# A change to a kernel

A Trainium2 kernel in Tile. Each change is traced through the code before it is run; then its result is given, and at the end why.

## The inputs

From the reference program:

~~~python
D_MODEL = 1024
BATCH = 1
SEQ = 512
DEPTH = 1
DEC_BATCH = 1
DEC_SEQ = 1024
PAST_LEN = 128
D_POOL = D_MODEL // 2
D_RWKV = D_MODEL - D_POOL
POOL_WINDOWS = (2, 4, 8, 16)
N_POOL_GROUPS = len(POOL_WINDOWS)
POOL_GROUP = D_POOL // N_POOL_GROUPS
HEAD_DIM = 64
N_HEADS = D_RWKV // HEAD_DIM
R_DECAY = 64
R_AAA = 64
R_GATE = 160
N_DIR = 2
D_FF = 2816
P_RWKV = 3 * D_RWKV + N_DIR * R_DECAY + N_DIR * R_AAA + R_GATE
P_IN = D_POOL + P_RWKV
N_MOD = 9
RMS_EPS = 1e-6
GN_EPS = 64e-5
L2_EPS = 1e-12
kernel_name = "hybrid_pool_rwkv7_macaron_encoder"
_drawn_inputs = setup_inputs
def setup_inputs(seed: int = 0) -> dict:
    key = jax.random.key(seed)
    ks = iter(jax.random.split(key, 48))
    f32 = jnp.float32
    nrm = lambda shape, scale: scale * jax.random.normal(next(ks), shape, f32)
    L, D, F = DEPTH, D_MODEL, D_FF
    return {
        "x_prompt": nrm((BATCH, SEQ, D), 1.0),
        "x_sample": nrm((DEC_BATCH, DEC_SEQ, D), 1.0),
        "c_prompt": nrm((BATCH, D), 1.0),
        "c_sample": nrm((DEC_BATCH, D), 1.0),
        "ada_w": nrm((L, D, N_MOD * D), 0.5 * D ** -0.5),
        "ada_b": nrm((L, N_MOD * D), 0.01),
        "n1_pre": 1.0 + nrm((L, D), 0.05),
        "n1_post": 1.0 + nrm((L, D), 0.05),
        "f1_w1": nrm((L, D, F), D ** -0.5),
        "f1_w3": nrm((L, D, F), D ** -0.5),
        "f1_w2": nrm((L, F, D), F ** -0.5),
        "nm_pre": 1.0 + nrm((L, D), 0.05),
        "nm_post": 1.0 + nrm((L, D), 0.05),
        "w_in": nrm((L, D, P_IN), D ** -0.5),
        "shift_mu": jax.random.uniform(next(ks), (L, P_RWKV), f32),
        "pool_w": nrm((L, N_POOL_GROUPS, POOL_GROUP, POOL_GROUP), POOL_GROUP ** -0.5),
        "pool_scale": 1.0 + nrm((L, D_POOL), 0.1),
        "w0": -1.0 + nrm((L, N_DIR, D_RWKV), 0.5),
        "w2": nrm((L, N_DIR, R_DECAY, D_RWKV), R_DECAY ** -0.5),
        "a0": nrm((L, N_DIR, D_RWKV), 0.5),
        "a2": nrm((L, N_DIR, R_AAA, D_RWKV), 0.5 * R_AAA ** -0.5),
        "g2": nrm((L, R_GATE, D_RWKV), R_GATE ** -0.5),
        "k_k": 0.85 + nrm((L, D_RWKV), 0.05),
        "k_a": 1.0 + nrm((L, D_RWKV), 0.05),
        "r_k": nrm((L, D_RWKV), 0.5),
        "lnx_g": 1.0 + nrm((L, D_RWKV), 0.05),
        "lnx_b": nrm((L, D_RWKV), 0.01),
        "w_out": nrm((L, D, D), D ** -0.5),
        "n2_pre": 1.0 + nrm((L, D), 0.05),
        "n2_post": 1.0 + nrm((L, D), 0.05),
        "f2_w1": nrm((L, D, F), D ** -0.5),
        "f2_w3": nrm((L, D, F), D ** -0.5),
        "f2_w2": nrm((L, F, D), F ** -0.5),
    }
def setup_inputs(seed=0):
    import zlib
    import numpy as np
    out = dict(_drawn_inputs(seed))
    spreads = {}
    factors = {'ada_b': 4.013,
     'n1_pre': 4.813,
     'n1_post': 6.992,
     'nm_pre': 2.693,
     'nm_post': 3.946,
     'pool_scale': 13.205,
     'w2': 3.737,
     'k_k': 64.0,
     'k_a': 4.307,
     'lnx_g': 64.0,
     'lnx_b': 64.0,
     'n2_pre': 5.64,
     'n2_post': 7.981,
     'w0': 6.266}
    for name, (base, spread) in spreads.items():
        noise = np.random.default_rng([zlib.crc32(name.encode()), seed]).standard_normal(out[name].shape)
        drawn = base * np.exp(spread * noise) if base else spread * noise
        out[name] = __import__('jax').numpy.asarray(drawn.astype(out[name].dtype))
    for name, factor in factors.items():
        out[name] = (out[name] * factor).astype(out[name].dtype)
    return out
~~~

## The kernel

This version passes the check below. Parts that the changes do not touch are left out, as marked.

~~~python
import math
from contextlib import ExitStack
import concourse.bass as bass
import concourse.tile as tile
from concourse import mybir
from concourse.masks import make_identity
from concourse._compat import with_exitstack
F32 = mybir.dt.float32
F32R = mybir.dt.float32r
I32 = mybir.dt.int32
AF = mybir.ActivationFunctionType
ALU = mybir.AluOpType
PSUM = bass.MemoryType.PSUM
DRAM = bass.MemoryType.DRAM
P = 128
D = 1024
KT = D // P
DFF = 2816
NF = DFF // P
TB = 512
L = 64
NC = TB // L
DECAY_C = math.exp(-0.5)
# ... lines 24 to 26 left out
WINDOWS = (2, 4, 8, 16)
# ... lines 28 to 34 left out
def encoder_kernel(ctx, tc, x_prompt, x_sample, c_prompt, c_sample, ada_w, ada_b, n1_pre, n1_post,
# ... lines 36 to 39 left out
    V, S, G, T = nc.vector, nc.scalar, nc.gpsimd, nc.tensor
# ... lines 41 to 46 left out
    mp = ctx.enter_context(tc.tile_pool(name="main", bufs=1))
# ... lines 48 to 56 left out
    def mt(shape, tag, bufs, dt=F32, pool=None):
        return (pool or mp).tile(shape, dt, name=nm(tag), tag=tag, bufs=bufs)
    def pt(shape, tag, bufs, pool=None):
        return (pool or pm).tile(shape, F32, name=nm(tag), tag=tag, bufs=bufs)
    class Proc:
        def __init__(self, gen, prio):
            self.gen, self.prio, self.ready, self.cond = gen, prio, 0.0, None
# ... lines 64 to 91 left out
    def has(*k):
        return lambda: all(x in flags for x in k)
# ... lines 94 to 114 left out
        G.affine_select(out=mask[64 * half:64 * half + 64, 0, :], in_=mask[64 * half:64 * half + 64, 0, :],
                        pattern=[[1, L]], compare_op=ALU.is_gt, fill=0.0, base=0, channel_multiplier=-1)
        G.affine_select(out=mask[64 * half:64 * half + 64, 1, :], in_=mask[64 * half:64 * half + 64, 1, :],
                        pattern=[[1, L]], compare_op=ALU.is_ge, fill=0.0, base=0, channel_multiplier=-1)
# ... lines 119 to 123 left out
    for gi, w in enumerate(WINDOWS):
# ... lines 125 to 174 left out
        V.tensor_scalar(muh, mu, 0.5, None, op0=ALU.mult)
        V.tensor_scalar(w0h, vB[:, 20:36], 0.5, None, op0=ALU.mult)
        V.tensor_scalar(kah, kav, 0.5, None, op0=ALU.mult)
# ... lines 178 to 181 left out
    coef = ct([P, 9, KT, 2], name="coef")
    def ada_finish(g):
# ... lines 184 to 187 left out
        post = lambda o, m, i, c: V.scalar_tensor_tensor(coef[:, o], m, c, vec(i), ALU.mult, ALU.mult)
# ... lines 189 to 203 left out
    def ada_gen(pool, groups, lag, hook=None):
        items = [(g, kt) for g in groups for kt in range(KT)]
        tiles = {}
        def load(i):
            if i < len(items):
                g, kt = items[i]
                n = 2048 if g < 4 else 1024
                t = mt([P, 2048], "ada", 3, pool=pool)
                nc.sync.dma_start(t[:, 0:n], ada_w[0, kt * P:(kt + 1) * P, g * 2048:g * 2048 + n])
                tiles[i] = t
# ... lines 214 to 216 left out
        for i, (g, kt) in enumerate(items):
# ... lines 218 to 228 left out
            if kt == KT - 1:
                if mr is None:
                    mr = mt([P, TB], "modrow", 1, pool=pool)
                    G.memset(mr, 0.0)
                for j in range(nch):
                    S.activation(mr[32 * j:32 * j + 2, :], po[32 * j:32 * j + 2, :], AF.Copy)
# ... lines 235 to 238 left out
                msl = slice(16 * g, 16 * g + 4 * nch)
# ... lines 240 to 245 left out
        flags.add(("ada", groups[-1]))
    class WStream:
        def __init__(self, items):
            self.items, self.raw, self.out = items, {}, {}
# ... lines 250 to 290 stand in the diff
    zcols += [("p", j, j * P) for j in range(4)]
    NAHEAD = 5
    def z_order(ahead):
        o = [("z", c, [0]) for c in range(ahead)] + [("z", c, [1]) for c in range(ahead)]
        for c in range(ahead, len(zcols)):
            if c == max(ahead, 4):
                o.append(("g",))
# ... lines 298 to 306 stand in the diff
    def take(k):
        yield lambda: k not in held
        held.add(k)
    def give(k):
        held.remove(k)
    def rsqrt(x, n, tag="ry", bufs=2):
        t = mt([P, 16], "rt", 2)
        y = mt([P, 16], tag, bufs)
        V.tensor_scalar(t[:, 0:n].bitcast(I32), x.bitcast(I32), 1, None, op0=ALU.logical_shift_right)
        V.tensor_scalar(y[:, 0:n].bitcast(I32), t[:, 0:n].bitcast(I32), -1, 0x5F3759DF, op0=ALU.mult, op1=ALU.add)
        for _ in range(4):
            V.scalar_tensor_tensor(t[:, 0:n], y[:, 0:n], -0.5, x, ALU.mult, ALU.mult)
            V.tensor_tensor(t[:, 0:n], t[:, 0:n], y[:, 0:n], ALU.mult)
# ... lines 320 to 336 stand in the diff
            ms = mt([P, 16], "ms", 2)
            V.tensor_scalar(ms[:, 0:4], pr[:, 0:4], 1.0 / D, RMS_EPS, op0=ALU.mult, op1=ALU.add)
            self.r = rsqrt(ms[:, 0:4], 4, "rstat", 6)
    def bcast(r):
# ... lines 341 to 343 left out
        rb = mt([P, TB], "rb", 1)
        S.activation(rb, pb, AF.Copy)
        return rb
    NB = 3
    GROUP = (1, 1, 0)
    xs = [dt_([KT, P, TB], "xs") for _ in range(NB)]
# ... lines 350 to 355 stand in the diff
        nc.sync.dma_start(t, src[kt])
        return t
    def xget_of(src):
        nxt = {0: xload(src, 0)}
        def get(kt):
            if kt + 1 < KT:
                nxt[kt + 1] = xload(src, kt + 1)
            return nxt.pop(kt)
        return get
    def h_tiles(key, pool=None):
        hbuf[key] = (mt([P, KT, TB], "hh", 1, F32R, pool), mt([P, KT, TB], "hl", 1, F32R, pool))
        return hbuf[key]
    def prenorm(key, stat, xget, ci, g, pool=None, fast=False):
        yield from take("norm")
        rb = bcast(stat)
        yield 440, 1500
# ... lines 372 to 384 stand in the diff
        acc = mt([P, TB], "xacc", 1, pool=pool)
        def load(tt):
            xt = mt([P, D], "xst", 2, pool=pool)
            nc.sync.dma_start(xt, XIN[b][tt * P:(tt + 1) * P, :])
            return xt
        nxt = load(0)
        yield 0, 6000
        for tt in range(4):
            xt, nxt = nxt, (load(tt + 1) if tt < 3 else None)
            tsl = slice(tt * P, (tt + 1) * P)
            for hf in range(2):
                px = pt([P, TB], "sM", 2, pool=ps)
                for k4 in range(4):
                    kt = hf * 4 + k4
                    tr(px[:, k4 * P:(k4 + 1) * P], xt[:, kt * P:(kt + 1) * P], ident)
                if keep is not None:
                    xo = keep[:, hf * 4:hf * 4 + 4, tsl]
                else:
# ... lines 403 to 409 stand in the diff
                    V.tensor_tensor(acc[:, tsl], sq[:, 0, :], sq[:, 1, :], ALU.add)
                else:
                    V.tensor_tensor(sq[:, 0, :], sq[:, 0, :], sq[:, 1, :], ALU.add)
                    V.tensor_tensor(acc[:, tsl], acc[:, tsl], sq[:, 0, :], ALU.add)
                yield 440, 1500
        sq = Sumsq()
        sq.acc = acc
        sq.finish()
        stats[("x1", b)] = sq.r
        yield 20, 2000
        flags.add(("x1", b))
    def mm3(out, w, h, sl, first, last):
        (wh, wl), (hh, hl) = w, h
        mm(out, wh[:, sl], hh, start=first, stop=False)
        mm(out, wh[:, sl], hl, start=False, stop=False)
# ... lines 425 to 431 stand in the diff
        yield from take("norm")
        sq.finish()
        yield 20, 2200
        rb = bcast(sq.r)
        yield 440, 1300
        sq2 = Sumsq()
        xget = xget_of(xs[b])
        for kt in range(KT):
            xk = xget(kt)
            V.tensor_tensor(y[:, kt, :], y[:, kt, :], rb, ALU.mult)
            V.scalar_tensor_tensor(y[:, kt, :], y[:, kt, :], coef[:, ci, kt, g:g + 1], xk, ALU.mult, ALU.add)
            if not last:
                nc.sync.dma_start(xs[b][kt], y[:, kt, :])
                sq2.add(y[:, kt, :])
                yield 0, 1900
            else:
                yield 0, 1400
# ... lines 449 to 455 stand in the diff
        if last:
            pass
        else:
            yield 0, 1500
# ... lines 460 to 462 left out
        give("acc")
        give("norm")
        flags.add((stage, b))
    def ffn_gen(b, which, key, on_h_free=None, ypool=None):
        yield has(key)
        yield lambda: not zq and "zfin" not in held
        hh, hl = hbuf[key]
        y = None
# ... lines 471 to 481 stand in the diff
            S.activation(gh, s, AF.Copy)
            V.tensor_tensor(gl, s, gh.bitcast(F32), ALU.subtract)
            gt[f] = (gh, gl)
        sq = Sumsq()
        def yacc(c):
# ... lines 487 to 497 stand in the diff
                    S.activation(y[:, d, :], py, AF.Copy)
                else:
                    V.tensor_tensor(y[:, d, :], y[:, d, :], py, ALU.add)
                if c == NF // 2 - 1:
                    sq.add(y[:, d, :])
                yield 1300, 0
            del gt[2 * c], gt[2 * c + 1]
        NCH = NF // 2
        for c in range(NCH):
            yield from uv(2 * c)
            if c and c < NCH - 1:
                yield from yacc(c - 1)
            yield from uv(2 * c + 1)
        if on_h_free:
            on_h_free()
        yield from yacc(NCH - 2)
        yield from take("acc")
        yield from yacc(NCH - 1)
        ybuf[(which, b)] = y
        spawn(post_gen(b, "x%d" % (2 if which == 1 else 4), y, sq, 2 if which == 1 else 8, last=(which == 2)), 1)
    GT = (TB, 2 * TB)
    zs = [{k: dt_([n, P, GT[g]], f"z{k}{g}") for k, n in
           (("r", 4), ("k", 4), ("v", 4), ("kk", 4), ("w", 1), ("a", 1), ("g", 4))} for g in range(2)]
# ... lines 521 to 525 left out
    def z_finish(g, blocks, kind, j, zt, zw_, gt):
        TT = GT[g]
# ... lines 528 to 530 left out
        if kind == "p":
            w_ = WINDOWS[j]
# ... lines 533 to 540 left out
            V.tensor_tensor(cur[:, PAD:PAD + w_ // 2], cur[:, PAD:PAD + w_ // 2], edge[:, j, 0, 0:w_ // 2], ALU.mult)
            if w_ > 2:
                e = w_ // 2 - 1
                V.tensor_tensor(cur[:, PAD + TT - e:PAD + TT], cur[:, PAD + TT - e:PAD + TT],
                                edge[:, j, 1, 0:e], ALU.mult)
            V.scalar_tensor_tensor(mid, cur[:, PAD:PAD + TT], 1.0 / w_, mid, ALU.mult, ALU.subtract)
            yield 0, 2500
# ... lines 548 to 554 stand in the diff
            return
        if kind == "gw":
            for jj in range(4):
                for i, b in enumerate(blocks):
                    pg = pt([P, TB], "y", 2)
                    sl = slice(jj * P, (jj + 1) * P)
# ... lines 561 to 567 stand in the diff
            return
        mi = {"r": j, "k": 4 + j, "v": 8 + j, "w": 12, "a": 13, "g": 14}.get(kind)
        zo = zw_("zout")
        out = zo[:, 0:TT]
        pr = slice(96, 128) if kind == "g2" else slice(0, P)
# ... lines 573 to 576 left out
        S.activation(out[pr], mid[pr], AF.Copy, scale=mcol1)
# ... lines 578 to 580 left out
        if kind == "w":
            S.activation(out, out, AF.Tanh)
            nc.sync.dma_start(Z["w"][0], out)
        if kind in ("g", "g2"):
            S.activation(out[pr], out[pr], AF.Tanh, scale=0.5)
# ... lines 586 to 588 left out
        if kind == "k":
            kr = zw_("zsum")[:, 0:TT]
            S.activation(kr, out, AF.Copy, scale=kkv[:, j:j + 1])
            sq = zw_("zsq")
# ... lines 593 to 597 left out
            ss = mt([P, 16], "ms", 2)
# ... lines 599 to 612 left out
    def zfin_gen(g):
        while True:
# ... lines 615 to 622 left out
            yield from f
            zq.pop(0)
            held.discard("zfin")
    def z_gen(g, order, blocks, keys, zp, on_h_free=None):
        TT = GT[g]
        tags = z_tags(zp)
        zw_ = lambda tag: mt([P, TT + 2 * PAD], *tags[tag], pool=zp)
# ... lines 630 to 632 left out
        last = len(order) - 1
        for oi, x in enumerate(order):
            if x[0] != "z":
                gt["w"] = mt([P, KT, TB], "y", 1)
                nc.sync.dma_start(gt["w"][:, 0, :], g2[0, 0:P, :])
                nc.sync.dma_start(gt["w"][96:128, 1, :], g2[0, P:P + 32, :])
                nc.sync.dma_start(gt["w"][:, 2, :].rearrange("p (g f) -> p g f", g=4), pool_w[0].rearrange("g c d -> c g d"))
                zq.append(z_finish(g, blocks, "gw", 0, None, zw_, gt))
                continue
            kind, j, c0 = zcols[x[1]]
# ... lines 643 to 649 stand in the diff
                G.memset(zt[:, 0:PAD], 0.0)
                G.memset(zt[:, PAD + TT:TT + 2 * PAD], 0.0)
            zt = raw[x[1]]
            for i in todo:
                yield has(keys[i])
                pz = pt([P, TB], "u" if (x[1] + i) % 2 == 0 else "v", 1)
                yield from dense(pz, w, hbuf[keys[i]])
                S.activation(zt[:, PAD + i * TB:PAD + (i + 1) * TB], pz, AF.Copy)
            if oi == last and on_h_free:
                on_h_free()
            if todo[-1] == len(blocks) - 1:
                zq.append(z_finish(g, blocks, kind, j, zt, zw_, gt))
        zq.append(None)
    class ScanBufs:
        def __init__(self, sp):
            self.sp = sp
            f = lambda shape, n: sp.tile(shape, F32, name=nm(n), tag=n, bufs=1)
            self.AR = f([P, 2, 2, 4, 2, L], "AR")
            self.BKt = f([P, 2, 2, 4, P], "BKt")
            self.UV = f([P, 2, 2, 4, 2, L], "UV")
            self.MM = f([P, 32, 2, L], "MM")
# ... lines 671 to 677 stand in the diff
            self.yT, self.bq = {}, {}
    GL = 4 * L
    def st_(sb, shape, tag, bufs=1):
        return sb.sp.tile(shape, F32, name=nm(tag), tag=tag, bufs=bufs)
    def cview(ap):
        a = [list(x) for x in ap.ap]
        s_, n_ = a[-1]
        return bass.AP(tensor=ap.tensor, offset=ap.offset, ap=a[:-1] + [[s_ * L, n_ // L], [s_, L]])
    def scan_prep(sb, g):
# ... lines 687 to 693 stand in the diff
        def load(n):
            if n >= len(groups):
                return None
            p, hf, gi = groups[n]
            ld = {}
            t = 2 * hf + gi
            toks = [slice(b * GL, (b + 1) * GL) for b in (t, nblk - 1 - t)]
            ld["wa"] = st_(sb, [P, 2, GL], "in_wa")
            for i, k_ in enumerate(("w", "a")):
                for d in range(2):
                    nc.sync.dma_start(ld["wa"][64 * d:64 * d + 64, i, :], Z[k_][0][64 * d:64 * d + 64, toks[d]])
            for k_ in ("k", "kk", "r"):
                ld[k_] = st_(sb, [P, 2, GL], "in_" + k_)
                for d in range(2):
                    nc.sync.dma_start(ld[k_][:, d, :], Z[k_][p][:, toks[d]])
            ld["vp"] = st_(sb, [P, 2, L + GL], "vp")
            G.memset(ld["vp"][:, :, 0:L], 0.0)
            nc.sync.dma_start(ld["vp"][:, 0, L:], Z["v"][p][:, toks[0]])
            ld["vin"] = st_(sb, [P, GL], "vin")
            nc.sync.dma_start(ld["vin"], Z["v"][p][:, toks[1]])
            return ld
        yield has(("z", g))
        ld = load(0)
        yield 0, 4000
        flat = lambda x: x.rearrange("p d l -> p (d l)")
# ... lines 719 to 728 stand in the diff
            fs = slice(p * P, (p + 1) * P)
            sg = st_(sb, [P, 2, GL], "sg")
            ta = st_(sb, [P, 2, GL], "ta")
            for i, (dst, wt, o) in enumerate(((sg, w2s, 0), (ta, a2s, 8))):
                for d in range(2):
                    rows = slice(64 * d, 64 * d + 64)
                    pl = pt([P, TB], "sM", 2, pool=ps)
                    mm(pl[:, 0:GL], wt[rows, fs], ld["wa"][rows, i, :])
                    S.activation(dst[:, d, :], pl[:, 0:GL], AF.Tanh,
                                 bias=w0h[:, o + 4 * d + p:o + 4 * d + p + 1], scale=0.5)
                yield 860, 1000
            cs = st_(sb, [P, 2, GL], "cs")
            V.tensor_scalar(sg, sg, 0.5, 0.5, op0=ALU.mult, op1=ALU.add)
            for d in range(2):
                V.tensor_tensor_scan(rd[d](cs[:, d, :]), rst[:, 0:GL], rd[d](sg[:, d, :]), 0.0, ALU.mult, ALU.add)
            kd = ld["wa"]
            G.tensor_scalar(kd, ta, kah[:, p:p + 1], kam[:, p:p + 1], op0=ALU.mult, op1=ALU.add)
# ... lines 746 to 751 stand in the diff
            BK = st_(sb, [P, 4, 2, L], "BK")
            def bk(d):
                V.scalar_tensor_tensor(BK[:, :, 0, :], cview(rd[d](ta[:, d, :])), 0.5, cview(rd[d](pinv[:, d, :])),
                                       ALU.mult, ALU.mult)
                V.tensor_tensor(BK[:, :, 1, :], cview(rd[d](kd[:, d, :])), cview(rd[d](pinv[:, d, :])), ALU.mult)
            bk(0)
            for d in range(2):
                q = sb.bq[p][:, blks[d] * GL:(blks[d] + 1) * GL]
                if t >= nh:
                    tq = ta[:, 0, :]
                    V.scalar_tensor_tensor(tq, kd[:, d, :], rkv[:, p:p + 1], ld["r"][:, d, :], ALU.mult, ALU.mult)
                    G.tensor_tensor(q, q, tq, ALU.add)
                else:
                    V.scalar_tensor_tensor(q, kd[:, d, :], rkv[:, p:p + 1], ld["r"][:, d, :], ALU.mult, ALU.mult)
            yield 0, 2000
# ... lines 767 to 777 stand in the diff
                    tr(pk[:, c * P:(c + 1) * P], ld["vp"][:, d, c * L:c * L + P], ident)
                S.activation(UV[64:128, gi, d].rearrange("p c h f -> p (c h f)"), pk[64:128, :], AF.Copy)
                yield 440, 500
            for d in range(2):
                pk = pt([P, TB], "sM", 2, pool=ps)
                for c in range(4):
                    tr(pk[:, c * P:(c + 1) * P], BK[:, c, :, :].rearrange("p s l -> p (s l)"), ident)
                S.activation(BKt[:, gi, d].rearrange("p c f -> p (c f)"), pk, AF.Copy)
                yield 440, 500
                pM = [pt([P, TB], "sM", 2, pool=ps) for h in range(2)]
                for c in range(4):
                    for h in range(2):
                        hs_ = slice(64 * h, 64 * h + 64)
                        mm(pM[h][:, c * P:(c + 1) * P], BK[hs_, c, :, :].rearrange("p s l -> p (s l)"),
                           AR[hs_, gi, d, c, :, :].rearrange("p s l -> p (s l)"))
                if d == 0:
                    bk(1)
                for h in range(2):
                    u0 = gi * 16 + d * 8 + h * 4
                    V.tensor_tensor(MM[:, u0:u0 + 4].rearrange("p c s l -> p c (s l)"),
                                    pM[h].rearrange("p (c f) -> p c f", f=P),
                                    mask.rearrange("p s l -> p (s l)").unsqueeze(1).to_broadcast([P, 4, P]), ALU.mult)
                if d == 0:
                    nld = load(n + 1)
                yield 1700, 1500
            ld = nld
            if gi == 0:
                continue
            V.transpose(NX[0:32], MM[0:32, :, 0, 0:32].rearrange("p u t -> p t u"))
            V.transpose(NX[32:64], MM[32:64, :, 0, 32:64].rearrange("p u t -> p t u"))
            yield 0, 2300
            for j in range(30, 0, -1):
                k_ = 31 - j
                tmp = sb.iw[64:128]
                t3 = tmp[:, 0:k_ * j].rearrange("p (t s) -> p t s", s=j)
                V.tensor_tensor(t3, NX[:, j:j + 1, 0:j].to_broadcast([64, k_, j]),
# ... lines 814 to 820 stand in the diff
            V.transpose(MM[32:64, :, 0, 32:64].rearrange("p u t -> p t u"), NX[32:64])
            V.transpose(MM[0:32, :, 0, 0:32].rearrange("p u t -> p t u"), NX[0:32])
            yield 0, 3000
            for b in range(2):
                pg = pt([P, TB], "sM", 2, pool=ps)
                for u in range(16):
                    mm(pg[32:64, u * 32:u * 32 + 32], MM[0:32, 16 * b + u, 0, 32:64], XG[0:32, 16 * b + u, :])
                S.activation(XG[32:64, 16 * b:16 * b + 16].rearrange("p u i -> p (u i)"), pg[32:64, :], AF.Copy)
                yield 350, 600
            for b in range(2):
                pe = pt([P, TB], "sM", 2, pool=ps)
                for u in range(16):
                    mm(pe[0:32, u * 32:u * 32 + 32], XG[32:64, 16 * b + u, :], MM[32:64, 16 * b + u, 0, 32:64])
                S.activation(MM[0:32, 16 * b:16 * b + 16, 0, 32:64], pe[0:32, :].rearrange("p (u i) -> p u i", i=32),
                             AF.Copy)
                flags.add(("inv", g, m, b))
                yield 550, 600
# ... lines 838 to 844 stand in the diff
            for hf in range(nh):
                m = p * nh + hf
                for c8 in range(8):
                    gi, c = c8 // 4, c8 % 4
                    if c == 0:
                        yield has(("inv", g, m, gi))
                    zero = hf == 0 and c8 == 0
                    lastc = hf == nh - 1 and c8 == 7
                    us = [gi * 16 + d * 8 + h * 4 + c for h in range(2)]
                    if not zero:
                        mm(Wp, AR[:, gi, d, c, 0, :], SBD[:, d, :], stop=False)
                    for h in range(2):
                        mm(Wp[:, h * L:(h + 1) * L], MM[64:128, us[h], 0, :], UV[64:128, gi, d, c, h, :], start=zero)
                    wsb = sb.iw[0:64, d * P:(d + 1) * P]
# ... lines 859 to 865 stand in the diff
                    S.activation(UV[0:64, gi, d, c].rearrange("p h f -> p (h f)"), Up, AF.Copy)
                    yield 240, 700
                    if not lastc:
                        for h in range(2):
                            hs_ = slice(64 * h, 64 * h + 64)
                            mm(bank[hs_, 0:L], BKt[:, gi, d, c, hs_], UV[:, gi, d, c, h, :])
                    yo = 256 + c * L
                    if not zero:
                        mm(bank[:, yo:yo + L], SBD[:, d, :], AR[:, gi, d, c, 1, :], stop=False)
                    for h in range(2):
                        mm(bank[64 * h:64 * h + 64, yo:yo + L], UV[:, gi, d, c, h, :], MM[:, us[h], 1, :], start=zero)
# ... lines 877 to 883 stand in the diff
                                V.scalar_tensor_tensor(SBD[hs_, d, hs_], bank[hs_, 0:L], pl_, s0p[hs_, hs_],
                                                       ALU.mult, ALU.add)
# ... lines 886 to 892 stand in the diff
                            V.tensor_tensor(o, o, bank[:, 256:512], ALU.add)
                        else:
                            S.activation(o, bank[:, 256:512], AF.Copy)
                        flags.add(("st", g, m, gi, d))
                    yield 700, 900
    def scan_post(sb, g):
        nblk = GT[g] // GL
        nh = nblk // 2
        Z = zs[g]
        for p in range(4):
            for t in range(nh, nblk):
                m = p * nh + t // 2
                yield has(("st", g, m, t % 2, 0), ("st", g, m, t % 2, 1))
                for gb in (t, nblk - 1 - t):
                    sl = slice(gb * GL, (gb + 1) * GL)
                    gt_ = st_(sb, [P, GL], "pg")
# ... lines 909 to 915 stand in the diff
                    S.activation(y, pc[:, 0, :], AF.Copy)
                    sq = st_(sb, [P, GL], "psq")
                    S.activation(sq, y, AF.Square)
                    bv = sb.bq[p][:, sl]
                    S.activation(bv, pc[:, 1, :], AF.Copy)
                    yield 860, 1800
                    pr = pt([P, TB], "sM", 2, pool=ps)
                    for tt in range(2):
                        mm(pr[:, 2 * tt:2 * tt + 2], sq[:, tt * P:(tt + 1) * P], bones2)
                    var = mt([P, 16], "ms", 2)
                    V.tensor_scalar(var[:, 0:4], pr[:, 0:4], 1.0 / 64, GN_EPS, op0=ALU.mult, op1=ALU.add)
                    r_ = rsqrt(var[:, 0:4], 4)
                    V.tensor_copy(sq.rearrange("p (t h f) -> p t h f", h=2, f=64),
                                  r_.rearrange("p (t h) -> p t h", h=2).unsqueeze(3).to_broadcast([P, 2, 2, 64]))
                    G.tensor_tensor(vt, vt, bv, ALU.mult)
                    yield 20, 2500
                    pr = pt([P, TB], "sM", 2, pool=ps)
                    for tt in range(2):
                        tr(pr[:, tt * P:(tt + 1) * P], sq[:, tt * P:(tt + 1) * P], ident)
                    V.tensor_tensor(y, y, pr[:, 0:GL], ALU.mult)
                    V.tensor_scalar(y, y, lgv[:, p:p + 1], lbv[:, p:p + 1], op0=ALU.mult, op1=ALU.add)
                    G.tensor_tensor(y, y, vt, ALU.add)
                    G.tensor_tensor(y, y, gt_, ALU.mult)
                    b, o = (2, gb * GL) if g == 0 else (gb // 2, (gb % 2) * GL)
                    nc.sync.dma_start(ms_[b][4 + p][:, o:o + GL], y)
                    yield 220, 1500
            flags.add(("post", g, p))
        flags.add(("m", g))
    def mload_gen(b, key, pool=None):
        yield has(("m", GROUP[b]))
        yield from take("norm")
        hh, hl = h_tiles(key, pool)
        xget = xget_of(ms_[b])
        for kt in range(KT):
            t = xget(kt)
            S.activation(hh[:, kt, :], t, AF.Copy)
            V.tensor_tensor(hl[:, kt, :], t, hh[:, kt, :].bitcast(F32), ALU.subtract)
            yield 0, 800
        give("norm")
        flags.add(key)
    def wout_gen(b, key, on_h_free=None, ypool=None):
        yield has(key)
        yield from take("acc")
        y = None
# ... lines 960 to 966 stand in the diff
            sq.add(y[:, j, :])
        if on_h_free:
            on_h_free()
        ybuf[(0, b)] = y
        spawn(post_gen(b, "x3", y, sq, 5), 1)
    def seq(*gens):
        for f in gens:
            yield from f()
    def then(cond, fn):
        yield cond
        yield from fn()
    def ysrc(which, b):
        y = ybuf[(which, b)]
        return lambda kt: y[:, kt, :]
    with tc.tile_pool(name="early", bufs=1, reuse_waits="tile") as ep:
        with tc.tile_pool(name="ada", bufs=1, reuse_waits="tile") as ap:
            xy = mt([P, KT, TB], "y", 1)
            spawn(xin_gen(0, ap, xy), 1)
            spawn(ada_gen(ap, [0], 0, vectors), 2)
            run_until(has(("x1", 0), ("ada", 0)))
            spawn(then(has(("x1", 0)), lambda: prenorm(("h1", 0), stats[("x1", 0)], lambda kt: xy[:, kt, :], 0, 1,
# ... lines 988 to 998 left out
        with tc.tile_pool(name="zpool", bufs=1, reuse_waits="tile") as zp:
# ... lines 1000 to 1002 left out
            def mainB():
                yield from z_gen(1, zoS, [0, 1], [("hm", 0), ("hm", 1)], zp, free_z)
                flags.add("B")
            spawn(mainB(), 3)
            run_until(has("B", ("z", 1)))
    with tc.tile_pool(name="late", bufs=1, reuse_waits="tile") as lp:
        sb = ScanBufs(lp)
        def scans(g):
            spawn(scan_state(sb, g, 0), 0)
            spawn(scan_state(sb, g, 1), 0)
            spawn(scan_post(sb, g), 1)
            spawn(scan_prep(sb, g), 2)
        def mainC():
            yield from ffn_gen(2, 1, ("h1", 2))
            spawn(then(has(("x2", 2)), lambda: prenorm(("hm", 2), stats[("x2", 2)], ysrc(1, 2), 3, 0)), 1)
            yield from z_gen(0, zoP, [2], [("hm", 2)], None)
            spawn(mload_gen(0, ("m", 0, "h")), 1)
            yield from wout_gen(0, ("m", 0, "h"))
            spawn(then(has(("x3", 0)), lambda: prenorm(("h2", 0), stats[("x3", 0)], ysrc(0, 0), 6, 1)), 1)
            yield from ffn_gen(0, 2, ("h2", 0), lambda: spawn(mload_gen(1, ("m", 1, "h")), 1))
            flags.add("D")
        scans(1)
        spawn(mainC(), 3)
        run_until(has(("m", 1)))
# ... lines 1027 to 1032 stand in the diff
            yield from wout_gen(1, ("m", 1, "h"))
            spawn(then(has(("x3", 1)), lambda: prenorm(("h2", 1), stats[("x3", 1)], ysrc(0, 1), 6, 1)), 1)
            yield from wout_gen(2, ("m", 2, "h"), None, tp)
            spawn(then(has(("x3", 2)), lambda: prenorm(("h2", 2), stats[("x3", 2)], ysrc(0, 2), 6, 0, tp)), 1)
            yield from ffn_gen(1, 2, ("h2", 1))
            yield from ffn_gen(2, 2, ("h2", 2), None, tp)
        spawn(mainE(), 3)
        run_until(lambda: not procs)
_INS = ['x_prompt', 'x_sample', 'c_prompt', 'c_sample', 'ada_w', 'ada_b', 'n1_pre', 'n1_post', 'f1_w1', 'f1_w3',
        'f1_w2', 'nm_pre', 'nm_post', 'w_in', 'shift_mu', 'pool_w', 'pool_scale', 'w0', 'w2', 'a0', 'a2', 'g2',
        'k_k', 'k_a', 'r_k', 'lnx_g', 'lnx_b', 'w_out', 'n2_pre', 'n2_post', 'f2_w1', 'f2_w3', 'f2_w2']
_OUTS = [((1, 512, 1024), 'float32'), ((1, 1024, 1024), 'float32')]
def kernel(**inputs):
# ... lines 1046 to 1048 left out
    from concourse import mybir as _mybir
    from concourse.bass_utils import run_bass_kernel_spmd as _run
    nc = _bacc.Bacc("TRN2", target_bir_lowering=False, num_devices=1)
    arrays, args = {}, []
    for name in _INS:
        a = _np.ascontiguousarray(inputs[name])
        arrays[f"in_{name}_dram"] = a
        args.append(nc.dram_tensor(f"in_{name}_dram", a.shape, _mybir.dt.from_np(a.dtype), kind="ExternalInput").ap())
    for i, (shape, dtype) in enumerate(_OUTS):
        dt = _mybir.dt.from_np(_np.dtype(dtype))
        args.append(nc.dram_tensor(f"out_{i}_dram", shape, dt, kind="ExternalOutput").ap())
# ... lines 1060 to 1063 left out
~~~

## The check

Each version is built for the chip and then run in the instruction-level simulator with its race detector on. The run must end, and the outputs must be finite and agree with the reference within bounds. A version can fail by a data race, a semaphore race, a deadlock, NaN or inf, wrong values, a read of memory that it has not written, or a refusal by the build. The simulator fills memory that was never written with NaN and refuses most reads of bytes that still belong to an earlier tile. Tile gives a tile its slot at its first write; tiles of one tag take their slots in the order in which the code first writes them, while other ready work may be reordered; a deadlock over slots is found when the kernel is built. The race detector takes semaphore waits and drains, with what follows from them, as order. Queue order serves between TensorE's matmuls and transposes, except in the row-tile case below; on another engine it does not order a compute instruction's write after an earlier compute instruction's read, whatever the distance. It also counts as data races, when nothing orders them, two engines on one PSUM bank and 32-partition quadrant, reads included; two matmuls from different row tiles of one tiling mode into one bank and quadrant; and two Pool instructions in which different Q7 cores both read or both write the same 16 partitions, the cores being counted from each operand's start partition. A wait on an engine's compute instruction covers its earlier compute instructions. Most reads of SBUF or PSUM bytes last written under another tensor's name are refused, padding included.

## Change 1, to the kernel above

~~~diff
--- before.py
+++ after.py
@@ -250,41 +250,39 @@
             self.i, self.nl, self.ns = 0, 0, 0
         def load(self, upto):
             while self.nl <= min(upto, len(self.items) - 1):
-                t = mt([P, D], "wraw", 3)
-                for d_, s_ in self.items[self.nl](t):
-                    nc.sync.dma_start(d_, s_)
+                t = mt([P, TB], "wraw", 5)
+                vw, src = self.items[self.nl]
+                nc.sync.dma_start(t.rearrange("p (k f) -> p k f", f=P) if vw else t, src)
                 self.raw[self.nl] = t
                 self.nl += 1
         def split(self, upto):
             while self.ns <= min(upto, len(self.items) - 1):
                 self.load(self.ns)
                 t = self.raw.pop(self.ns)
-                wh = mt([P, D], "whi", 3, F32R)
-                wl = mt([P, D], "wlo", 3, F32R)
+                wh = mt([P, TB], "whi", 5, F32R)
+                wl = mt([P, TB], "wlo", 5, F32R)
                 S.activation(wh, t, AF.Copy)
                 G.tensor_tensor(wl, t, wh.bitcast(F32), ALU.subtract)
                 self.out[self.ns] = (wh, wl)
                 self.ns += 1
-        def get(self, ahead=2):
+        def get(self):
             i = self.i
             self.i += 1
-            self.split(i + ahead)
-            self.load(i + ahead + 3)
+            self.split(i + 3)
+            self.load(i + 8)
             return self.out.pop(i)
     def cols(w, c0):
-        return lambda t: [(t.rearrange("p (k f) -> p k f", f=P),
-                           w[0, :, c0:c0 + P].rearrange("(k p) f -> p k f", p=P))]
+        v = w[0, :, c0:c0 + P].rearrange("(k p) f -> p k f", p=P)
+        return [(True, v[:, 0:4, :]), (True, v[:, 4:8, :])]
     def ffn_items(w1, w3, w2):
-        row = lambda f: (lambda t: [(t, w2[0, f * P:(f + 1) * P, :])])
-        up = lambda f: [cols(w1, f * P), cols(w3, f * P)]
+        up = lambda f: cols(w1, f * P) + cols(w3, f * P)
+        row = lambda f, e: (False, w2[0, f * P:(f + 1) * P, e * TB:(e + 1) * TB])
+        down = lambda c: [row(2 * c + i, e) for e in range(2) for i in range(2)]
         it = []
-        for c in range(NF // 2):
-            y_ = [row(2 * c - 2), row(2 * c - 1)] if c else []
-            if c < NF // 2 - 1:
-                it += up(2 * c) + y_ + up(2 * c + 1)
-            else:
-                it += up(2 * c) + up(2 * c + 1) + y_
-        return it + [row(NF - 2), row(NF - 1)]
+        for c in range(NF // 2 - 1):
+            it += up(2 * c) + (down(c - 1) if c else []) + up(2 * c + 1)
+        c = NF // 2 - 1
+        return it + up(2 * c) + up(2 * c + 1) + down(c - 1) + down(c)
     zcols = [("w", 0, 2048), ("a", 0, 2176), ("g", 0, 2304), ("g2", 0, 2336)]
     for j in range(4):
         zcols += [("k", j, 1024 + j * P), ("r", j, 512 + j * P), ("v", j, 1536 + j * P)]
@@ -298,9 +296,9 @@
             o.append(("z", c, [0, 1]))
         return o
     def z_items(order):
-        return [cols(w_in, zcols[x[1]][2]) for x in order if x[0] == "z"]
+        return [i for x in order if x[0] == "z" for i in cols(w_in, zcols[x[1]][2])]
     zoS, zoP = z_order(NAHEAD), z_order(0)
-    o_items = [cols(w_out, j * P) for j in range(KT)]
+    o_items = [i for j in range(KT) for i in cols(w_out, j * P)]
     F1, F2 = ffn_items(f1_w1, f1_w3, f1_w2), ffn_items(f2_w1, f2_w3, f2_w2)
     ws = WStream(F1 + F1 + z_items(zoS) + F1 + z_items(zoP) + o_items + F2 + o_items + o_items + F2 + F2)
     held = set()
@@ -320,17 +318,22 @@
             V.scalar_tensor_tensor(y[:, 0:n], t[:, 0:n], 1.5, y[:, 0:n], ALU.add, ALU.mult)
         return y[:, 0:n]
     class Sumsq:
-        def __init__(self, eng=None):
-            self.acc, self.eng = None, eng or V
+        def __init__(self):
+            self.acc = self.pend = None
         def add(self, ap):
+            self.flush()
             if self.acc is None:
                 self.acc = mt([P, TB], "acc", 1)
                 S.activation(self.acc, ap, AF.Square)
             else:
-                sq = mt([P, TB], "sq", 2)
-                S.activation(sq, ap, AF.Square)
-                self.eng.tensor_tensor(self.acc, self.acc, sq, ALU.add)
+                self.pend = mt([P, TB], "ss", 1)
+                S.activation(self.pend, ap, AF.Square)
+        def flush(self):
+            if self.pend is not None:
+                V.tensor_tensor(self.acc, self.acc, self.pend, ALU.add)
+                self.pend = None
         def finish(self):
+            self.flush()
             pr = pt([P, TB], "y", 2)
             for j in range(4):
                 mm(pr[:, j:j + 1], self.acc[:, j * P:(j + 1) * P], ones_col)
@@ -350,6 +353,7 @@
     XIN = (x_sample[0, 0:TB, :], x_sample[0, TB:2 * TB, :], x_prompt[0])
     YOUT = (y_sample[0, 0:TB, :], y_sample[0, TB:2 * TB, :], y_prompt[0])
     stats, hbuf, ybuf = {}, {}, {}
+    tailp = []
     zq = []
     def xload(src, kt):
         t = mt([P, TB], "xk", 2)
@@ -372,13 +376,19 @@
         hh, hl = h_tiles(key, pool)
         if xget is None:
             xget = xget_of(xs[key[1]])
-        for kt in range(KT):
-            t = mt([P, TB], "sq", 2)
-            (V if fast else G).tensor_tensor(t, xget(kt), rb, ALU.mult)
-            S.activation(t, t, AF.Identity, bias=coef[:, ci + 1, kt, g:g + 1], scale=coef[:, ci, kt, g:g + 1])
-            S.activation(hh[:, kt, :], t, AF.Copy)
-            V.tensor_tensor(hl[:, kt, :], t, hh[:, kt, :].bitcast(F32), ALU.subtract)
+        yield from take("sq")
+        prev = None
+        for kt in range(KT + 1):
+            if kt < KT:
+                t = mt([P, TB], "sq", 2)
+                (V if fast else G).tensor_tensor(t, xget(kt), rb, ALU.mult)
+                S.activation(t, t, AF.Identity, bias=coef[:, ci + 1, kt, g:g + 1], scale=coef[:, ci, kt, g:g + 1])
+                S.activation(hh[:, kt, :], t, AF.Copy)
+            if kt:
+                V.tensor_tensor(hl[:, kt - 1, :], prev, hh[:, kt - 1, :].bitcast(F32), ALU.subtract)
+            prev = t
             yield 0, 1300
+        give("sq")
         give("norm")
         flags.add(key)
     def xin_gen(b, pool, keep=None):
@@ -403,7 +413,7 @@
                     xo = mt([P, 4, P], "xk", 2)
                 S.activation(xo, px.rearrange("p (k t) -> p k t", t=P), AF.Copy)
                 nc.scalar.dma_start(xs[b][hf * 4:hf * 4 + 4, :, tsl].rearrange("k p t -> p k t"), xo)
-                sq = mt([P, 4, P], "sq", 2)
+                sq = mt([P, 4, P], "xsq", 1, pool=pool)
                 V.tensor_tensor(sq, xo, xo, ALU.mult)
                 V.tensor_tensor(sq[:, 0:2, :], sq[:, 0:2, :], sq[:, 2:4, :], ALU.add)
                 if hf == 0:
@@ -425,7 +435,10 @@
         mm(out, wl[:, sl], hh, start=False, stop=last)
     def dense(out, w, h):
         for kt in range(KT):
-            mm3(out, w, (h[0][:, kt, :], h[1][:, kt, :]), slice(kt * P, (kt + 1) * P), kt == 0, kt == KT - 1)
+            if kt % 4 == 0:
+                w_ = ws.get() if w is None else w[kt // 4]
+            q = (kt % 4) * P
+            mm3(out, w_, (h[0][:, kt, :], h[1][:, kt, :]), slice(q, q + P), kt == 0, kt == KT - 1)
             yield 650, 0
     def post_gen(b, stage, y, sq, ci, last=False):
         g = GROUP[b]
@@ -449,7 +462,7 @@
                 px = pt([P, TB], "y", 2)
                 for tt in range(4):
                     tr(px[:, tt * P:(tt + 1) * P], y[:, kt, tt * P:(tt + 1) * P], ident)
-                xt = mt([P, 4, P], "sq", 2)
+                xt = mt([P, 4, P], "rb2", 2, pool=tailp[0]) if tailp else mt([P, 4, P], "s", 1)
                 S.activation(xt.rearrange("p t f -> p (t f)"), px, AF.Copy)
                 nc.sync.dma_start(YOUT[b][:, kt * P:(kt + 1) * P].rearrange("(t p) f -> p t f", p=P), xt)
                 yield 440, 0
@@ -471,11 +484,11 @@
         gt = {}
         def uv(f):
             pu = pt([P, TB], "u", 1)
-            yield from dense(pu, ws.get(), (hh, hl))
+            yield from dense(pu, None, (hh, hl))
             s = mt([P, TB], "s", 1)
             S.activation(s, pu, AF.Silu)
             pv_ = pt([P, TB], "v", 1)
-            yield from dense(pv_, ws.get(), (hh, hl))
+            yield from dense(pv_, None, (hh, hl))
             V.tensor_tensor(s, s, pv_, ALU.mult)
             gh = mt([P, TB], "gh", 4, F32R)
             gl = mt([P, TB], "gl", 4, F32R)
@@ -487,11 +500,12 @@
             nonlocal y
             if c == 0:
                 y = mt([P, KT, TB], "y", 1, pool=ypool)
-            wa = ws.get()
-            wb = ws.get(1)
             for d in range(KT):
+                if d % 4 == 0:
+                    wa = ws.get()
+                    wb = ws.get()
                 py = pt([P, TB], "y", 2)
-                sl = slice(d * P, (d + 1) * P)
+                sl = slice((d % 4) * P, (d % 4) * P + P)
                 mm3(py, wa, gt[2 * c], sl, True, False)
                 mm3(py, wb, gt[2 * c + 1], sl, False, True)
                 if c == 0:
@@ -548,7 +562,7 @@
             for i, b in enumerate(blocks):
                 pz = pt([P, TB], "y", 2)
                 mm(pz, gt["w"][:, 2, j * P:(j + 1) * P], zt[:, PAD + i * TB:PAD + (i + 1) * TB])
-                o = mt([P, TB], "sq", 2)
+                o = mt([P, TB], "s", 1)
                 S.activation(o, pz, AF.Copy, scale=pscale[:, j:j + 1])
                 nc.sync.dma_start(ms_[b][j], o)
                 yield 860, 300
@@ -561,7 +575,7 @@
                     ts = slice(i * TB, (i + 1) * TB)
                     mm(pg, gt["w"][:, 0, sl], gt["g"][:, ts], stop=False)
                     mm(pg, gt["w"][96:128, 1, sl], gt["g2"][96:128, ts], start=False)
-                    o = mt([P, TB], "sq", 2)
+                    o = mt([P, TB], "s", 1)
                     S.activation(o, pg, AF.Copy)
                     nc.sync.dma_start(Z["g"][jj][:, ts], o)
                     yield 1700, 300
@@ -643,7 +657,7 @@
             todo = [i for i in x[2] if i < len(blocks)]
             if not todo:
                 continue
-            w = ws.get()
+            w = None if len(todo) == 1 else [ws.get(), ws.get()]
             if x[1] not in raw:
                 yield lambda: len(zq) <= max(1, nraw - 2)
                 zt = raw[x[1]] = zw_("zraw")
@@ -671,7 +685,8 @@
             self.NXG = f([P, 32, 32], "NXG")
             self.iw = f([P, 2 * P], "iw")
             self.SBD = f([P, 2, P], "SBD")
-            self.Pt = f([P, 2, 2, 4, L + 1], "Pt")
+            self.Pt = f([P, 2, 4, L + 1], "Pt")
+            self.PL = f([P, 2, 2, 2, 4], "PL")
             self.bank = [ps.tile([P, TB], F32, name=nm("sb"), tag=f"s{d}", bufs=1) for d in range(2)]
             G.memset(self.SBD, 0.0)
             G.memset(self.Pt, 1.0)
@@ -687,7 +702,7 @@
         nblk = GT[g] // GL
         nh = nblk // 2
         Z = zs[g]
-        AR, BKt, UV, MM, Pt = sb.AR, sb.BKt, sb.UV, sb.MM, sb.Pt
+        AR, BKt, UV, MM, Pt, PL = sb.AR, sb.BKt, sb.UV, sb.MM, sb.Pt, sb.PL
         XG, NX = sb.NXG[0:64], sb.NXG[64:128]
         rd = (lambda ap: ap, rev)
         groups = [(p, hf, gi) for p in range(4) for hf in range(nh) for gi in range(2)]
@@ -719,10 +734,9 @@
         for n, (p, hf, gi) in enumerate(groups):
             m = p * nh + hf
             if hf == 0 and gi == 0:
-                if p >= 1:
-                    yield has(("post", g, p - 1))
-                sb.bq[p] = st_(sb, [P, GT[g]], "bq")
-                sb.yT[p] = st_(sb, [P, GT[g]], "yT")
+                if p >= 2:
+                    yield has(("post", g, p - 2))
+                sb.bq[p] = st_(sb, [P, GT[g]], "bq", 2)
             t = 2 * hf + gi
             blks = (t, nblk - 1 - t)
             G.tensor_copy(ld["vp"][:, 1, L:], rev(ld["vin"][:, :]))
@@ -746,6 +760,9 @@
             yield 0, 2000
             pinv = sg
             S.activation(flat(pinv), flat(cs), AF.Exp, scale=DECAY_C)
+            for d in range(2):
+                S.activation(Pt[:, d, :, 1:], cview(rd[d](cs[:, d, :])), AF.Exp, scale=-DECAY_C)
+            G.tensor_copy(PL[:, m % 2, gi], Pt[:, :, :, L])
             G.tensor_tensor(flat(kd), flat(kd), flat(ld["k"]), ALU.mult)
             V.scalar_tensor_tensor(flat(ta), flat(ta), 1.0, flat(ld["kk"]), ALU.add, ALU.mult)
             yield 0, 2500
@@ -767,11 +784,9 @@
             if m > 0:
                 yield has(("st", g, m - 1, gi, 0), ("st", g, m - 1, gi, 1))
             for d in range(2):
-                S.activation(Pt[:, gi, d, :, 1:], cview(rd[d](cs[:, d, :])), AF.Exp, scale=-DECAY_C)
-            for d in range(2):
                 kk, r = rd[d](ld["kk"][:, d, :]), rd[d](ld["r"][:, d, :])
-                V.scalar_tensor_tensor(AR[:, gi, d, :, 0, :], cview(kk), -1.0, Pt[:, gi, d, :, 0:L], ALU.mult, ALU.mult)
-                V.tensor_tensor(AR[:, gi, d, :, 1, :], cview(r), Pt[:, gi, d, :, 1:], ALU.mult)
+                V.scalar_tensor_tensor(AR[:, gi, d, :, 0, :], cview(kk), -1.0, Pt[:, d, :, 0:L], ALU.mult, ALU.mult)
+                V.tensor_tensor(AR[:, gi, d, :, 1, :], cview(r), Pt[:, d, :, 1:], ALU.mult)
             for d in range(2):
                 pk = pt([P, TB], "sM", 2, pool=ps)
                 for c in range(4):
@@ -814,7 +829,7 @@
                                 NX[:, j + 1:32, j:j + 1].to_broadcast([64, k_, j]), ALU.mult)
                 V.tensor_tensor(NX[:, j + 1:32, 0:j], NX[:, j + 1:32, 0:j], t3, ALU.add)
                 if j % 3 == 1:
-                    yield 0, 3 * (180 + 2 * k_ * j)
+                    yield 0, 3 * (130 + 1.6 * k_ * j)
             nxd = NX.rearrange("p t s -> p (t s)")
             V.memset(bass.AP(tensor=nxd.tensor, offset=nxd.offset, ap=[list(nxd.ap[0]), [33, 32]]), 1.0)
             V.transpose(XG[0:32].rearrange("p u i -> p i u"), NX[0:32].rearrange("p t s -> p s t"))
@@ -838,7 +853,7 @@
     def scan_state(sb, g, d):
         nblk = GT[g] // GL
         nh = nblk // 2
-        AR, BKt, UV, MM, SBD, Pt, bank = sb.AR, sb.BKt, sb.UV, sb.MM, sb.SBD, sb.Pt, sb.bank[d]
+        AR, BKt, UV, MM, SBD, PL, bank = sb.AR, sb.BKt, sb.UV, sb.MM, sb.SBD, sb.PL, sb.bank[d]
         Wp = bank[0:64, 0:P]
         Up = bank[0:64, P:2 * P]
         for p in range(4):
@@ -859,7 +874,7 @@
                     S.activation(wsb, Wp, AF.Copy)
                     if not zero and not lastc:
                         s0p = st_(sb, [P, P], f"s0p{d}")
-                        G.tensor_scalar(s0p, SBD[:, d, :], Pt[:, gi, d, c, L:L + 1], 0.0, op0=ALU.mult, op1=ALU.add)
+                        G.tensor_scalar(s0p, SBD[:, d, :], PL[:, m % 2, gi, d, c:c + 1], 0.0, op0=ALU.mult, op1=ALU.add)
                     yield (270 if zero else 480), 700
                     for h in range(2):
                         mm(Up[:, h * L:(h + 1) * L], MM[0:64, us[h], 0, :], wsb[:, h * L:(h + 1) * L])
@@ -877,7 +892,7 @@
                     if not lastc:
                         for h in range(2):
                             hs_ = slice(64 * h, 64 * h + 64)
-                            pl_ = Pt[hs_, gi, d, c, L:L + 1]
+                            pl_ = PL[hs_, m % 2, gi, d, c:c + 1]
                             if zero:
                                 V.tensor_scalar(SBD[hs_, d, hs_], bank[hs_, 0:L], pl_, None, op0=ALU.mult)
                             else:
@@ -886,7 +901,12 @@
                     if c == 3:
                         t = 2 * hf + gi
                         gb = t if d == 0 else nblk - 1 - t
-                        o = sb.yT[p][:, gb * GL:(gb + 1) * GL]
+                        if t == 0 and (g, p) not in sb.yT:
+                            if p >= 1:
+                                yield has(("post", g, p - 1))
+                            if (g, p) not in sb.yT:
+                                sb.yT[g, p] = st_(sb, [P, GT[g]], "yT")
+                        o = sb.yT[g, p][:, gb * GL:(gb + 1) * GL]
                         if d == 1:
                             o = rev(o)
                         if t >= nh:
@@ -909,7 +929,7 @@
                     nc.sync.dma_start(gt_, Z["g"][p][:, sl])
                     vt = st_(sb, [P, GL], "pv")
                     nc.sync.dma_start(vt, Z["v"][p][:, sl])
-                    y = sb.yT[p][:, sl]
+                    y = sb.yT[g, p][:, sl]
                     pc = pt([P, 2, GL], "sM", 2, pool=ps)
                     mm(pc[:, 0, :], center, y)
                     mm(pc[:, 1, :], bones, sb.bq[p][:, sl])
@@ -960,7 +980,7 @@
         sq = Sumsq()
         for j in range(KT):
             pz = pt([P, TB], "u" if j % 2 == 0 else "v", 1)
-            yield from dense(pz, ws.get(), hbuf[key])
+            yield from dense(pz, None, hbuf[key])
             if y is None:
                 y = mt([P, KT, TB], "y", 1, pool=ypool)
             S.activation(y[:, j, :], pz, AF.Copy)
@@ -1027,6 +1047,7 @@
         scans(0)
         run_until(has(("m", 0)))
     with tc.tile_pool(name="tail", bufs=1, reuse_waits="tile") as tp:
+        tailp.append(tp)
         def mainE():
             yield has("D")
             spawn(mload_gen(2, ("m", 2, "h"), tp), 1)
~~~

### Trace

1. The diff, hunk by hunk.
   - WStream: tags `wraw`, `whi`, `wlo` go from 3 × [P,1024] to 5 × [P,512]. Items become half matrices; `get` splits to i+3 and loads to i+8.
   - `cols`, `ffn_items`, `z_items`, `o_items`: each matrix yields two items, and `down` orders rows by output half.
   - Sumsq: the add is delayed through `pend`, tag `ss`, one slot.
   - `tailp`: list that receives the tail pool.
   - prenorm: low-part subtraction delayed one trip, under the lock `sq`.
   - xin: `sq` moves to `xsq` in its own pool.
   - `dense`: fetches weights itself when `w is None`; `uv`, `yacc`, z and wout follow.
   - Output tiles move to `s` (1 slot) or `rb2` (2 slots, tail).
   - Scan: `Pt` loses its gi axis, `PL` holds chunk-end decays, `bq` gets two slots, `yT` is allocated in `scan_state`.

2. Weight slots. At `get` number i, `split(i + 3)` leaves items i..i+3 in `out`. In `yacc`, `wa` is item i and `wb` item i+1; the second call splits to i+4, so i..i+4 are live, five tiles on five slots. The z case `[ws.get(), ws.get()]` is the same. In `dense`, the call at kt=4 splits to i+4 while tile i has all its matmuls written. Raw tiles: after `split(i+3)`, `load(i + 8)` leaves i+4..i+8, five again, and the slot of i+8 belongs to i+3, just read by the split. The second call moves both windows by one. No cycle.

3. Does the item order match consumption? NF=22, so `NF // 2` is 11. For c=0 the items are four for uv(0) and four for uv(1), with no down part. For c=5: up(10), down(4), up(11), matching `uv(10)`, `yacc(4)`, `uv(11)`. For c=10: up(20), up(21), down(9), down(10), matching the final `yacc(NCH - 2)` and `yacc(NCH - 1)`. Inside `yacc`, d=0 takes rows 2c and 2c+1 with e=0; d=4 takes them with e=1. The slice `(d % 4) * P` stays within 512. For `cols`, w1's two halves come before w3's, as `pu` precedes `pv_`. In z, block 0 and block 1 of the first five columns are separate order entries, each with two items; an entry `[0, 1]` fetches two once. With `blocks=[2]`, `todo` is [0] and `dense` fetches two. Counts agree. The DMA shapes are [P,4,128] on both sides, or [P,512].

4. Sumsq. Can two Sumsq objects hold `ss` at once and block each other? `sq.add` in ffn runs only at c == 10, after `take("acc")`; wout also takes `acc` before adding; post_gen ends with `give("acc")`. Within post_gen `sq.finish()` flushes before `sq2` adds. Each `add` begins with `self.flush()`, so the old reader is written before the new Square. xin assigns `sq.acc` and leaves `pend` None. One holder at a time; the slot turns over. The last pending square is added by the flush in `finish`.

5. prenorm, nine trips. Trip 0 writes t0 and `hh[0]`. Trip 1 writes t1, then `hl[0]` from t0. Trip 2 needs the slot of t0, whose last reader was written on trip 1. Trip 8 writes no t and computes `hl[7]` from `prev`, set to t7 at the end of trip 7. The flag follows the loop. All printed prenorm calls hold `norm` before `sq`, so the locks have one order.

6. Tag `s`, now shared. `uv` keeps `s` over the yields of the second `dense`. Could an output tile wait on it in a cycle? z_finish uses `s`, but ffn_gen first waits for `not zq and "zfin" not in held`, and z_gen runs in the same main sequence as ffn, so no uv overlaps a z_finish. A final post_gen overlaps later uv work only for blocks 1 and 2, and perhaps a late block 0; `tailp.append(tp)` runs before mainE is spawned, so these use `rb2`. Before that, block 0's post follows mainC's last ffn. Closed by the append line.

7. `Pt` and `PL`. `Pt` is all 1.0 from the memset; each group writes columns 1..64 of both directions from `cs`, after `cs` is scanned and before any reuse shown. `Pt[:, :, :, L]` is [P,2,4], the shape of `PL[:, m % 2, gi]`. It is SBUF on both sides, legal for Pool, at start partition 0. AR still reads columns 0:L and 1:; the next group's write of `Pt` is held by Tile's dependency on these readers.
   Could `PL` for m overwrite m-2 before it is read? The write comes before the wait for ("st", g, m-1, gi). But group (m-1, gi), earlier in the same generator, waited for ("st", g, m-2, gi) in both directions. That flag is added after the c=3 state update, so every reader of m-2 is already written and tracked. Example: m=2, gi=1 replaces slot 0 after the m=1, gi=1 wait for ("st", g, 0, 1). First read: state waits for ("inv", g, m, gi), set after both groups of m. The scalars `PL[:, ..., c:c+1]` and `PL[hs_, ...]` are [P,1] and [64,1], on the partitions of their tensors.

8. `bq`. With two slots, p=2 waits for post 0, so tile p-1 may still be read while p is written. `sb.bq[p]` keeps distinct entries. `scans(0)` comes after ("m", 1), so the second set replaces no entry in use.

9. `yT`. At t=0, c=3 the first direction allocates and the other finds the key. Both may wait for post p-1; the second test after the wait stops a double allocation. Post p-1 needs only the st flags of p-1, set by both directions before they reach p, and uses `sM` and its own tiles. No cycle.
   For g=0 the copy by d=1 at gb=1 must precede d=0's add at t=1. d=0 still has four chunks with several yields each after t=0, while d=1 resumes from the same condition; the driver's lines are left out. Both procs have priority 0 and equal costs, and the new wait brings them closer together. For g=1, blocks 2 and 3 are first written at d=1's t=1 and t=0, before d=0's t=2 and t=3. The write into the single slot waits for post's DMA, whose lines are all written before the flag.

10. PSUM and engines. `dense` keeps start at kt=0 and stop at kt=7 over the two weight tiles, so one accumulation group stays in one bank. As the Trainium skill's PSUM page has it, only the group's first matmul clears the bits; that matmul is unchanged. No Pool instruction touches PSUM. Waiting inside `scan_state` leaves its own bank untouched, since each direction has its own `s{d}`.

11. Space. Main loses 3 × 2 KiB on weights and gains 2 KiB for `ss`: net -4 KiB. The late pool gains 4 KiB for `bq` and loses about 2 KiB on `Pt`; the ada pool gains 2 KiB, tail 4 KiB. Nothing grows on balance.

12. Weighing. No fault was found. The riskiest new access is `PL[:, m % 2, gi]`, overwritten before the wait of its own group; the earlier wait `yield has(("st", g, m - 1, gi, 0), ("st", g, m - 1, gi, 1))` in the previous m closes it. The remaining doubt is the unseen driver's pacing of the two state directions. The forecast is a pass.

Verdict before the run: it passes the check (chance of passing: 83 in 100).

### Result

The version passed the check.

## Why change 1 passed

A near version deadlocked:

~~~text
DeadlockException: Deadlock detected!
Tile wraw2382_11978 (needed by I-11979, InstDMACopy from kernel.py::255) is waiting for a slot of tag 'wraw' of pool 'main' (bufs=5); all of that tag's slots are held by wraw2337_11599, wraw2343_11635, wraw2346_11657, wraw2354_11738, wraw2369_11868.
Tile yT2373_11928 (needed by I-11929, InstActivation from kernel.py::915) is waiting for a slot of tag 'yT' of pool 'late' (bufs=1); all of that tag's slots are held by yT2046_9791.
If the tiles on a line above must be live at the same time, raise bufs= for their tag or give some of them another tag.
  line 1081, in kernel: with _tile.TileContext(nc) as tc:
~~~

From that version to this one:

~~~diff
--- before.py
+++ after.py
@@ -902,10 +902,10 @@
                         t = 2 * hf + gi
                         gb = t if d == 0 else nblk - 1 - t
-                        if t == 0 and p not in sb.yT:
+                        if t == 0 and (g, p) not in sb.yT:
                             if p >= 1:
                                 yield has(("post", g, p - 1))
-                            if p not in sb.yT:
-                                sb.yT[p] = st_(sb, [P, GT[g]], "yT")
-                        o = sb.yT[p][:, gb * GL:(gb + 1) * GL]
+                            if (g, p) not in sb.yT:
+                                sb.yT[g, p] = st_(sb, [P, GT[g]], "yT")
+                        o = sb.yT[g, p][:, gb * GL:(gb + 1) * GL]
                         if d == 1:
                             o = rev(o)
@@ -930,5 +930,5 @@
                     vt = st_(sb, [P, GL], "pv")
                     nc.sync.dma_start(vt, Z["v"][p][:, sl])
-                    y = sb.yT[p][:, sl]
+                    y = sb.yT[g, p][:, sl]
                     pc = pt([P, 2, GL], "sM", 2, pool=ps)
                     mm(pc[:, 0, :], center, y)
~~~

The easiest place to break was the `yT` tile, now allocated in `scan_state`. `scans(1)` and `scans(0)` share one `ScanBufs`, so `sb.yT` outlives the first scan. The key `(g, p)` in `if t == 0 and (g, p) not in sb.yT:` makes the second scan take its own tiles and, for p >= 1, wait for `("post", g, p - 1)`.

With the key `p` alone, the second scan would find the first scan's entries for p = 0..3. The test would be false, so both the allocation and the wait would be skipped. Blocks of g = 0 would then be written into the old g = 1 tiles, which have 1024 columns and so fit.

The near version's message agrees. The `yT` tag has one slot, held by `yT2046_9791`, while `yT2373_11928` waits for it at an `InstActivation` of line 915, by the diff's line numbers `S.activation(o, bank[:, 256:512], AF.Copy)`. Later writes or reads of older g = 1 tiles by the g = 0 scan keep those tiles unreleased behind younger ones, so the slot order closes on itself; as all four g = 1 tiles are reused so, p = 0's tile already keeps the one slot and p = 1's tile waits for it. The `wraw` line is likely the knock-on wait. That the `yT` tag has one slot comes from the message, and that the tiles of one tag take their slots in first-write order comes from the builder's stated behaviour.

On a chip. No chip run of this version is shown, and a pass in the simulator leaves that open.

The trace in hindsight. The forecast was right, but step 9, which handled `yT`, did not name the deciding point: it checked the double allocation and the wait for post p-1 within one scan, never that the key carries g across `scans(1)` and `scans(0)`. Step 8 asked that reuse question only for `bq`, where each p assigns a new tile.

Step 12 ranks `PL` as the riskiest new access; the closing wait holds, but the near version broke at `yT`.

Step 6 counts block 2 among the final posts that overlap later uv work; `ffn_gen(2, 2, ...)` is the last ffn, so no uv work follows it.

Step 9's order of d=1's copy before d=0's add rests on the left-out driver; the pass settles that doubt for this schedule. Step 6 partly rests on it too.

To carry over. When a tile's allocation moves behind a "not in dictionary" test, check that the key separates every run that shares the dictionary; a stale entry skips both the new tile and the wait beside it.
